# A change to a kernel

A Trainium2 kernel in Tile for eight cores. Each change is traced through the code before it is run; then its result is given, and at the end why.

## The inputs

From the reference program:

~~~python
D_MODEL = 1024
BATCH = 1
SEQ = 1024
DEPTH = 2
EPS_RMS = 1e-6
EPS_LN = 1e-5
CONV_K = 4
CHUNK = 128
SSD_HEADS = 16
SSD_HEAD_DIM = 64
D_SSD = SSD_HEADS * SSD_HEAD_DIM
SSD_GROUPS = 2
SSD_STATE = 64
XBC = D_SSD + 2 * SSD_GROUPS * SSD_STATE
SGU_GROUPS = 8
SGU_CH = 128
D_SGU = SGU_GROUPS * SGU_CH
IN_COLS = D_SSD + XBC + SSD_HEADS + 2 * D_SGU
MIX_OUT = D_SSD + D_SGU
LRU_WIDTH = D_MODEL
LRU_HEADS = 8
LRU_BW = LRU_WIDTH // LRU_HEADS
LRU_C = 8.0
MOE_GROUPS = 4
EXPERTS_PER_GROUP = 8
N_EXPERTS = MOE_GROUPS * EXPERTS_PER_GROUP
TOP_K = 2
D_EXPERT = 512
DISPATCH_BLOCK = 128
N_EVEN = (DEPTH + 1) // 2
N_ODD = DEPTH // 2
kernel_name = "hybrid_ssd_sgu_rglru_hmoe"
~~~

The reference program's inputs, by name, type and shape, before any split over the cores:

~~~text
x: bfloat16 [1, 1024, 1024]
norm_mix: bfloat16 [2, 1024]
norm_ffn: bfloat16 [2, 1024]
norm_final: bfloat16 [1024]
ev_w_in: bfloat16 [1, 1024, 4368]
ev_conv_w: bfloat16 [1, 4, 1280]
ev_conv_b: bfloat16 [1, 1280]
ev_dt_bias: bfloat16 [1, 16]
ev_a_log: bfloat16 [1, 16]
ev_d_skip: bfloat16 [1, 16]
ev_ssd_norm: bfloat16 [1, 1024]
ev_ln_v_g: bfloat16 [1, 1024]
ev_ln_v_b: bfloat16 [1, 1024]
ev_spatial_w: bfloat16 [1, 8, 128, 128]
ev_spatial_b: bfloat16 [1, 8, 128]
ev_w_out: bfloat16 [1, 2048, 1024]
od_w_in: bfloat16 [1, 1024, 2048]
od_conv_w: bfloat16 [1, 4, 1024]
od_conv_b: bfloat16 [1, 1024]
od_w_a: bfloat16 [1, 8, 128, 128]
od_b_a: bfloat16 [1, 1024]
od_w_i: bfloat16 [1, 8, 128, 128]
od_b_i: bfloat16 [1, 1024]
od_lam: bfloat16 [1, 1024]
od_w_out: bfloat16 [1, 1024, 1024]
moe_w_group: bfloat16 [2, 1024, 4]
moe_b_group: bfloat16 [2, 4]
moe_w_expert: bfloat16 [2, 1024, 32]
moe_b_expert: bfloat16 [2, 32]
moe_w1: bfloat16 [2, 32, 1024, 512]
moe_w3: bfloat16 [2, 32, 1024, 512]
moe_w2: bfloat16 [2, 32, 512, 1024]
~~~

## The kernel

This version passes the check below. Parts that the changes do not touch are left out, as marked.

~~~python
from contextlib import ExitStack
import concourse.bass as bass
from concourse import mybir
from concourse.kernels.custom_comms.mesh import (
    tile_mesh_allgather_device,
    tile_mesh_alltoall_device,
)
F32 = mybir.dt.float32
F16 = mybir.dt.float16
BF = mybir.dt.bfloat16
I32 = mybir.dt.int32
OP = mybir.AluOpType
AF = mybir.ActivationFunctionType
AX = mybir.AxisListType
RG = [list(range(8))]
ET = mybir.EngineType
SYNC = mybir.DependencyInfo(mybir.DependencyClass.Sync, mybir.DependencyReason.DATA)
DBG = None
C8 = ("core_a", "core_b", "hbm")
def input_shard_spec():
    last = (None, C8)
    return {
# ... lines 23 to 40 left out
SPREAD = (3,), (0, 1, 3)
class Ker:
    def __init__(self, tc, ins, outs):
        self.tc, self.nc, self.ins, self.out = tc, tc.nc, ins, outs[0]
        self.bulks = []
        self.after = None
    def hold(self, d):
        if self.after is not None:
            self.tc.add_manual_dep(d.ins, self.after, SYNC, reason="loads leave the queues to an exchange")
    def ag(self, out, in_):
        tile_mesh_allgather_device(self.tc, out, in_, "R p f -> S p R f", replica_groups=RG)
    def a2a(self, out, in_):
        tile_mesh_alltoall_device(self.tc, out, in_, "R p S f -> S p R f", replica_groups=RG)
    def dump(self, name, ap):
        if DBG is None:
            return
        t = self.nc.dram_tensor("dbg_" + name, list(ap.shape), ap.dtype)
        self.nc.sync.dma_start(out=t[:] if len(ap.shape) == 1 else t[:, :], in_=ap)
        DBG.append(name)
    def psA(self):
        return self.psum.tile([128, 1024], F32, name="psA", tag="A", bufs=2)
    def psB(self, shape=None, dt=F32):
        return self.psum.tile(shape or [128, 512], dt, name="psB", tag="B", bufs=4)
    def consts(self, pool):
        nc = self.nc
        self.ones16 = pool.tile([128, 128], F16, name="ones16")
        nc.vector.memset(self.ones16[:], 1.0)
        self.zero16 = pool.tile([1, 128], F16, name="zero16")
        nc.vector.memset(self.zero16[:], 0.0)
        self.onesb = pool.tile([128, 128], BF, name="onesb")
        nc.vector.memset(self.onesb[:], 1.0)
        ones32 = pool.tile([128, 128], F32, name="ones32")
        nc.vector.memset(ones32[:], 1.0)
        self.ones32 = ones32
        self.base = pool.tile([128, 3, 32], F32, name="base")
        self.offs = [], []
        for l in range(2):
            o = 0
            for e in range(4):
                n = 32 if e in SPREAD[l] else 128
                self.offs[l].append(o)
                nc.gpsimd.iota(self.base[:, l, :].rearrange("p (r e) -> p r e", e=4)[:, :, e], pattern=[[n, 8]], base=o,
# ... lines 83 to 87 left out
        self.pidx = pool.tile([128, 1], F32, name="pidx")
        nc.gpsimd.iota(self.pidx[:], pattern=[[1, 1]], base=0, channel_multiplier=1,
                       allow_small_or_imprecise_dtypes=True)
        self.tokid = pool.tile([128, 8], F16, name="tokid")
        nc.gpsimd.iota(self.tokid[:], pattern=[[128, 8]], base=0, channel_multiplier=1,
                       allow_small_or_imprecise_dtypes=True)
        self.thr = pool.tile([128, 7], F32, name="thr")
        nc.gpsimd.iota(self.thr[:], pattern=[[128, 7]], base=128, channel_multiplier=0,
                       allow_small_or_imprecise_dtypes=True)
        self.mhalf = pool.tile([128, 16], F32, name="mhalf")
        nc.vector.memset(self.mhalf[:], -0.5)
        self.id32 = pool.tile([128, 128], F32, name="id32")
        nc.gpsimd.affine_select(out=self.id32[:], in_=ones32[:], pattern=[[1, 128]], compare_op=OP.is_equal,
                                fill=0.0, base=0, channel_multiplier=-1)
        self.idb = pool.tile([128, 128], BF, name="idb")
        nc.vector.tensor_copy(out=self.idb[:], in_=self.id32[:])
        self.id16 = pool.tile([128, 128], F16, name="id16")
        nc.vector.tensor_copy(out=self.id16[:], in_=self.id32[:])
        self.tri32 = pool.tile([128, 128], F32, name="tri32")
        nc.gpsimd.affine_select(out=self.tri32[:], in_=ones32[:], pattern=[[1, 128]], compare_op=OP.is_ge,
                                fill=0.0, base=0, channel_multiplier=-1)
        self.tri16 = pool.tile([128, 128], F16, name="tri16")
        nc.vector.tensor_copy(out=self.tri16[:], in_=self.tri32[:])
        self.tris16 = pool.tile([128, 128], F16, name="tris16")
        nc.gpsimd.affine_select(out=self.tris16[:], in_=self.ones16[:], pattern=[[1, 128]], compare_op=OP.is_gt,
                                fill=0.0, base=0, channel_multiplier=-1)
        self.maskneg = pool.tile([128, 128], F32, name="maskneg")
        nc.vector.tensor_scalar(out=self.maskneg[:], in0=self.tri32[:], scalar1=1e30, scalar2=-1e30,
                                op0=OP.mult, op1=OP.add)
        self.iota16 = pool.tile([128, 128], F16, name="iota16")
        nc.gpsimd.iota(self.iota16[:], pattern=[[1, 128]], base=0, channel_multiplier=0,
                       allow_small_or_imprecise_dtypes=True)
    def vec(self, pool, name, src, n=1, eng=None):
        nc = self.nc
        b = pool.tile([128, n], BF, name=name + "_b")
        self.hold((eng or nc.scalar).dma_start(out=b[:], in_=src.rearrange("(k p) -> p k", p=128),
                                               allow_slow_non_contiguous=True))
        f = pool.tile([128, n], F32, name=name)
        (nc.vector if eng is None else nc.gpsimd).tensor_copy(out=f[:], in_=b[:])
        return f
    def row(self, pool, name, src, n, eng=None):
        b = pool.tile([128, n], BF, name=name)
        self.hold((eng or self.nc.scalar).dma_start(out=b[:], in_=src.unsqueeze(0).to_broadcast([128, n])))
        return b
    def rstd(self, pool, out, ssq, n, eps):
        nc = self.nc
        nc.vector.tensor_scalar(out=out, in0=ssq, scalar1=1.0 / n, scalar2=eps, op0=OP.mult, op1=OP.add)
        if out.shape[-1] > 16:
            nc.vector.reciprocal(out=out, in_=out)
            nc.scalar.activation(out=out, in_=out, func=AF.Sqrt)
        else:
            nc.gpsimd.tensor_tensor(out=out, in0=out, in1=self.mhalf[:, 0:out.shape[-1]], op=OP.pow)
    def mixer0(self, x1, WP):
        with self.tc.manual_schedule(engines={ET.PE, ET.Activation, ET.DVE, ET.SP}):
            return self.mixer0_ordered(x1, WP)
    def mixer0_ordered(self, x1, WP):
        nc, tc, ins = self.nc, self.tc, self.ins
        pid = nc.sync.partition_id()
        with tc.sbuf_pool(name="m0", bufs=1) as P:
            poolA, poolS = ExitStack(), ExitStack()
            A = poolA.enter_context(tc.sbuf_pool(name="m0a", bufs=1, side="right"))
            S = poolS.enter_context(tc.sbuf_pool(name="m0s", bufs=1))
            gm = self.vec(P, "gm", ins["norm_mix"][0, :], 8)
            xt = P.tile([128, 8, 1024], BF, name="xt", tag="t16")
# ... lines 152 to 154 left out
            win = A.tile([128, 8, 642], BF, name="win")
# ... lines 156 to 165 left out
            cw = P.tile([128, 2, 5], BF, name="cw")
            cwv = ins["ev_conv_w"][0].rearrange("k c -> c k")
            cbv = ins["ev_conv_b"][0, :].unsqueeze(1)
            cwb = P.tile([64, 1], BF, name="cwb")
# ... lines 170 to 176 left out
            alogb = P.tile([128, 2], BF, name="alog")
            nc.sync.dma_start(out=alogb[:], in_=ins["ev_a_log"][0, :].unsqueeze(0).to_broadcast([128, 2]))
            dtb = P.tile([128, 2], BF, name="dtb")
            nc.sync.dma_start(out=dtb[:], in_=ins["ev_dt_bias"][0, :].unsqueeze(0).to_broadcast([128, 2]))
            spw = P.tile([128, 128], BF, name="spw")
            nc.sync.dma_start(out=spw[:], in_=ins["ev_spatial_w"][0, 0])
            lnb2 = P.tile([1, 128], BF, name="lnb2")
            nc.sync.dma_start(out=lnb2[:], in_=ins["ev_ln_v_b"][0:1, :])
            spb2 = P.tile([1, 128], BF, name="spb2")
            nc.sync.dma_start(out=spb2[:], in_=ins["ev_spatial_b"][0])
            pv3 = P.tile([128, 3], BF, name="pv3")
# ... lines 188 to 195 left out
            woutg = P.tile([128, 8, 1024], BF, name="woutg")
            ws = [self.load_expert(0, 0, WP)]
            xown = P.tile([128, 1024], BF, name="xown")
# ... lines 199 to 202 left out
            xg = A.tile([128, 8, 1024], F16, name="xg")
            xl = A.tile([128, 8, 1024], F16, name="xl")
            sz = P.tile([128, 1024], F32, name="sz")
            rtok = P.tile([128, 8], F32, name="rtok")
            def proj(ps, c0, k, fine=True):
                xx = (xg, xl) if fine else (xg,)
                for i, xi in enumerate(xx):
                    for hf in range(2):
                        nc.tensor.matmul(ps[:, hf * 512:(hf + 1) * 512], lhsT=win[:, k, c0:c0 + 128],
                                         rhs=xi[:, k, hf * 512:(hf + 1) * 512], start=k + i == 0,
                                         stop=k == 7 and i == len(xx) - 1)
            def xpose(k):
                pt = self.psB([128, 8, 128], BF)
                for c in range(8):
                    nc.tensor.transpose(pt[:, c, :], xt[:, c, k * 128:(k + 1) * 128], self.idb[:])
                pf = pt[:].rearrange("p c t -> p (c t)")
                nc.scalar.mul(out=xg[:, k, :], in_=pf, mul=gm[:, k:k + 1])
                nc.vector.scalar_tensor_tensor(out=xl[:, k, :], in0=pf, scalar=gm[:, k:k + 1], in1=xg[:, k, :],
                                               op0=OP.mult, op1=OP.subtract)
            y2 = P.tile([128, 1024], F32, name="y2")[:]
            def ssq(c):
                if c % 2:
                    nc.vector.scalar_tensor_tensor(out=y2, in0=xt[:, c, :], scalar=1.0, in1=xt[:, c, :], op0=OP.mult,
                                                   op1=OP.mult, accum_out=rtok[:, c:c + 1])
                else:
                    nc.scalar.activation(out=sz[:], in_=xt[:, c, :], func=AF.Square, accum_out=rtok[:, c:c + 1])
# ... lines 229 to 239 left out
            wouts = P.tile([128, 8, 1024], BF, name="wouts", tag="t16")
# ... lines 241 to 243 left out
            cwf = P.tile([128, 2, 5], F32, name="cwf")
            nc.gpsimd.tensor_copy(out=cwf[:], in_=cw[:])
            cwbf = P.tile([64, 1], F32, name="cwbf")
            nc.gpsimd.tensor_copy(out=cwbf[:], in_=cwb[:])
            pvf = P.tile([128, 3], F32, name="pvf")
            nc.gpsimd.tensor_copy(out=pvf[:], in_=pv3[:])
            dskf, gsf, lng = pvf[:, 0:1], pvf[:, 1:2], pvf[:, 2:3]
            spw16 = P.tile([128, 128], F16, name="spw16")
            nc.gpsimd.tensor_copy(out=spw16[:], in_=spw[:])
            lnbf = P.tile([1, 128], F32, name="lnbf")
            nc.gpsimd.tensor_copy(out=lnbf[:], in_=lnb2[:])
            v = P.tile([128, 8, 128], F32, name="v")
            st = P.tile([128, 16], F32, name="st")
            dtr = P.tile([128, 8, 2], F32, name="dtr")
            def vdt(c):
                pv = self.psB([128, 130])
                for i, xx in enumerate((xg, xl)):
                    for k in range(8):
                        nc.tensor.matmul(pv[:], lhsT=xx[:, k, c * 128:(c + 1) * 128], rhs=win[:, k, 0:130],
                                         start=i + k == 0, stop=i + k == 8)
                return pv
            def vout(c, pv):
                nc.scalar.activation(out=v[:, c, :], in_=pv[:, 0:128], func=AF.Gelu_apprx_tanh,
                                     scale=rtok[:, c:c + 1], accum_out=st[:, 2 * c:2 * c + 1])
                nc.scalar.mul(out=dtr[:, c, :], in_=pv[:, 128:130], mul=rtok[:, c:c + 1])
                nc.scalar.activation(out=sz[:, c * 128:(c + 1) * 128], in_=v[:, c, :], func=AF.Square,
                                     accum_out=st[:, 2 * c + 1:2 * c + 2])
            pvs = [vdt(c) for c in range(2)]
            rst = S.tile([128, 1024], F32, name="rst")
# ... lines 273 to 281 left out
            cbc = S.tile([128, 1027], F32, name="cbc", tag="w4", bufs=3)
            pads = []
            for i in range(2):
                pd = S.tile([128, 1027], F32, name="pad%d" % i, tag="w4", bufs=3)
# ... lines 286 to 289 left out
            WT = P.tile([128, 128], BF, name="WT")
# ... lines 291 to 297 left out
            wrow = P.tile([1, 128], F32, name="wrow")
            nc.vector.tensor_copy(out=wrow[:], in_=prow[:])
            accs = (y2, cbc[:, 0:1024])
            def conv(i, k):
                pd, acc = pads[i], accs[i]
                if k == 0:
                    nc.vector.tensor_scalar(out=acc, in0=pd[:, 0:1024], scalar1=cwf[:, i, 0:1], scalar2=None,
                                            op0=OP.mult)
                else:
                    nc.vector.scalar_tensor_tensor(out=acc, in0=pd[:, k:k + 1024], scalar=cwf[:, i, k:k + 1], in1=acc,
                                                   op0=OP.mult, op1=OP.add)
# ... lines 309 to 315 left out
            BTm = P.tile([128, 128], F32, name="BTm")
# ... lines 317 to 320 left out
            sta = P.tile([128, 8, 16], F32, name="sta")
            self.ag(sta[:], st[:])
            dtv = P.tile([128, 16], F32, name="dtv")
            ab = P.tile([128, 16], F32, name="ab")
            dr = dtr[:].rearrange("p c h -> p (c h)")
            ea = P.tile([128, 2], F32, name="ea")
# ... lines 327 to 331 left out
            for k in range(3):
                conv(1, k)
            nc.vector.scalar_tensor_tensor(out=dtv[:], in0=dr, scalar=0.0, in1=ab[:], op0=OP.max, op1=OP.add)
            adt = P.tile([128, 16], F32, name="adt")
            nc.vector.scalar_tensor_tensor(out=adt[:].rearrange("p (c h) -> p c h", h=2),
                                           in0=dtv[:].rearrange("p (c h) -> p c h", h=2), scalar=-1.0,
                                           in1=ea[:].unsqueeze(1).to_broadcast([128, 8, 2]), op0=OP.mult, op1=OP.mult)
            adh = P.tile([128, 2, 16], F16, name="adh")
# ... lines 340 to 342 left out
            BT = S.tile([64, 1024], F32, name="BT")
            CT = S.tile([64, 1024], F32, name="CT")
# ... lines 345 to 347 left out
            u = P.tile([128, 1024], F32, name="u")
# ... lines 349 to 354 left out
            acs = P.tile([128, 16], F32, name="acs")
            nc.vector.tensor_copy(out=acs[:], in_=pac[:])
            E = S.tile([128, 16, 128], F32, name="E")
            eC = S.tile([64, 16, 128], F32, name="eC")
            alast = P.tile([128, 16], F32, name="alast")
            xtok = S.tile([128, 1027], F32, name="xtok", tag="w4", bufs=3)[:, 0:1024].rearrange("p (c d) -> p c d", c=8)
            btok = S.tile([128, 8, 64], F16, name="btok")
            vn = S.tile([128, 8, 128], F16, name="vn", tag="vnl0")
            vl = S.tile([128, 8, 128], F16, name="vl", tag="vnl1")
            mu = P.tile([128, 8], F32, name="mu")
            var = P.tile([128, 8], F32, name="var")
            def vstat():
                sts = P.tile([128, 8, 2], F32, name="sts")
                nc.vector.tensor_reduce(out=sts[:].rearrange("p c i -> p (c i)"),
                                        in_=sta[:].rearrange("p r k -> p k r"), axis=AX.X, op=OP.add)
                nc.vector.tensor_scalar(out=mu[:], in0=sts[:, :, 0], scalar1=1.0 / 1024, scalar2=None, op0=OP.mult)
                nc.vector.tensor_tensor(out=var[:], in0=mu[:], in1=mu[:], op=OP.mult)
                nc.vector.scalar_tensor_tensor(out=var[:], in0=sts[:, :, 1], scalar=1.0 / 1024, in1=var[:],
                                               op0=OP.mult, op1=OP.subtract)
                nc.vector.tensor_scalar(out=var[:], in0=var[:], scalar1=0.0, scalar2=1e-5, op0=OP.max, op1=OP.add)
                nc.gpsimd.tensor_tensor(out=var[:], in0=var[:], in1=self.mhalf[:, 0:8], op=OP.pow)
            def vnorm(c):
                nc.vector.tensor_scalar(out=v[:, c, :], in0=v[:, c, :], scalar1=mu[:, c:c + 1],
                                        scalar2=var[:, c:c + 1], op0=OP.subtract, op1=OP.mult)
            for q in range(4):
# ... lines 380 to 385 left out
                D = E[:, 4 * q:4 * q + 4, :]
# ... lines 387 to 408 left out
            wst = P.tile([128, 16], F32, name="wst")
            nc.vector.tensor_tensor(out=wst[:], in0=alast[:], in1=acs[:], op=OP.subtract)
            nc.scalar.activation(out=wst[:], in_=wst[:], func=AF.Exp)
            cd = P.tile([64, 16], F32, name="cd")
# ... lines 413 to 418 left out
            xw = S.tile([128, 16, 64], F16, name="xw", tag="w2")
            nc.vector.tensor_tensor(out=xw[:], in0=xtok.rearrange("p c (h d) -> p (c h) d", h=2),
                                    in1=wst[:].unsqueeze(2).to_broadcast([128, 16, 64]), op=OP.mult)
            Cs = S.tile([64, 8, 2, 128], F16, name="Cs")
# ... lines 423 to 425 left out
            H = S.tile([128, 1027], F32, name="H", tag="w4", bufs=3)[0:64, 0:1024].rearrange("p (c d) -> p c d", c=8)
# ... lines 427 to 436 left out
            G = E
            def gmul(q):
                for c in range(4):
                    for h in range(2):
                        j = (4 * q + c) * 2 + h
                        nc.vector.scalar_tensor_tensor(out=G[:, j, :], in0=E[:, j, :], scalar=dtv[:, j:j + 1],
                                                       in1=pcbs[q][:, c, :], op0=OP.mult, op1=OP.mult)
# ... lines 444 to 485 left out
            H16 = S.tile([128, 16, 64], F16, name="H16", tag="w2")[0:64].rearrange("p (c h) d -> p c (h d)", h=2)
# ... lines 487 to 490 left out
            LR = self.right.enter_context(tc.sbuf_pool(name="later", bufs=1, side="right"))
# ... lines 492 to 494 left out
            def outg(i):
                for k in range(8):
                    for hf in range(2):
                        mm = nc.tensor.matmul(pb[:, hf * 512:(hf + 1) * 512], lhsT=grcv[:, i, k, :],
                                              rhs=woutg[:, k, hf * 512:(hf + 1) * 512], start=k + i == 0,
                                              stop=k + i == 8)
                        if i == 1 and k + hf == 0:
                            ws.append(self.load_last(0, WLc, mm.ins.name))
                            self.after = mm.ins.name
                            later.append(self.mixer1_params(LR))
                            later.append(self.moe_params(LR, 1, nc.sync))
                            self.after = None
            yhv = S.tile([128, 1027], F32, name="yh", tag="w4", bufs=3)[:, 0:1024].bitcast(F16)
# ... lines 508 to 536 left out
            yrcv = [S.tile([128, 8, 128], F16, name="yrcv%d" % i, tag="vnl%d" % i) for i in range(2)]
            sqs = S.tile([128, 8, 1], F32, name="sqs")
            sqr = S.tile([128, 8, 1], F32, name="sqr")
            with tc.collective(replica_groups=RG, shared_outs=[t[:] for t in yrcv] + [sqr[:]], sems=3) as cc:
                incs = [cc.remote_dma_broadcast_einops(yrcv[i][:], yh[:, i], remote_sem=cc.sems[i],
                                                       rearrange="R p S f -> S p R f") for i in range(2)]
# ... lines 543 to 553 left out
            rs = P.tile([128, 1], F32, name="rs")
            nc.vector.tensor_reduce(out=rs[:], in_=sqr[:, :, 0], axis=AX.X, op=OP.add)
            self.rstd(P, rs[:], rs[:], 1024, 1e-6)
            pa = self.psA()
# ... lines 558 to 569 left out
    def mixer1_params(self, P):
        nc, ins = self.nc, self.ins
        pid = nc.sync.partition_id()
        win = P.tile([128, 8, 256], BF, name="win1")
# ... lines 574 to 576 left out
        wai = P.tile([128, 2, 128], BF, name="wai")
        self.hold(nc.sync.dma_start(out=wai[:, 0, :], in_=ins["od_w_a"][0, 0]))
        self.hold(nc.sync.dma_start(out=wai[:, 1, :], in_=ins["od_w_i"][0, 0]))
        pv = P.tile([128, 8], BF, name="pv1")
# ... lines 581 to 587 left out
    def warm(self, n, rhs):
        ps = self.psB()
        for i in range(n):
            self.nc.tensor.matmul(ps[:], lhsT=self.id16[:], rhs=rhs, start=True, stop=True)
    def mixer1(self, P0, x, params, mid):
        with self.tc.sbuf_pool(name="m1", bufs=1) as P:
            mid(0, None)
            with self.tc.manual_schedule(engines={ET.PE, ET.Activation, ET.DVE}):
                return self.mixer1_ordered(P, P0, x, params, mid)
    def mixer1_ordered(self, P, P0, x, params, mid):
        nc, tc = self.nc, self.tc
        win, wai, pv, g, wout, mp = params
        halves = [slice(0, 512), slice(512, 1024)]
        junk = P.tile([128, 1024], F32, name="junk1")
        rs2 = P.tile([128, 2], F32, name="rs2")
# ... lines 603 to 605 left out
        rs = P.tile([128, 1], F32, name="rs1")
        nc.vector.tensor_tensor(out=rs[:], in0=rs2[:, 0:1], in1=rs2[:, 1:2], op=OP.add)
        self.rstd(P, rs[:], rs[:], 1024, 1e-6)
        h = P.tile([128, 1024], F16, name="h1")
        hs_ = P.tile([128, 2, 512], F16, name="hTs")
# ... lines 611 to 616 left out
        hT = [P.tile([128, 8, 512], F16, name="hT%d" % i) for i in range(2)]
        with tc.collective(replica_groups=RG, shared_outs=[t[:] for t in hT], sems=2) as cc:
            incs = [cc.remote_dma_broadcast_einops(hT[i][:], hs_[:, i], remote_sem=cc.sems[i],
                                                   repeat="R p f -> S p R f") for i in range(2)]
# ... lines 621 to 623 left out
        pvf = P.tile([128, 8], F32, name="pvf1")
# ... lines 625 to 627 left out
        sp = P.tile([128, 1], F32, name="sp1")
# ... lines 629 to 631 left out
        nlam = P.tile([128, 1], F32, name="nlam")
        nc.vector.tensor_scalar(out=nlam, in0=lam, scalar1=-1.0, scalar2=0.0, op0=OP.mult, op1=OP.max)
        nc.vector.tensor_tensor(out=sp[:], in0=sp[:], in1=nlam, op=OP.add)
        tb = P.tile([128, 1], F32, name="tb1")
        nc.scalar.activation(out=tb[:], in_=sp[:], func=AF.Exp)
        c4 = P.tile([128, 2], F32, name="c4")
        nc.vector.tensor_scalar(out=c4[:, 0:1], in0=sp[:], scalar1=-4.0, scalar2=None, op0=OP.mult)
        nc.vector.tensor_scalar(out=c4[:, 1:2], in0=sp[:], scalar1=2.0, scalar2=None, op0=OP.mult)
        bah = P.tile([128, 2], F32, name="bah")
        nc.vector.tensor_scalar(out=bah[:, 0:1], in0=ba, scalar1=0.5, scalar2=None, op0=OP.mult)
        nc.vector.tensor_scalar(out=bah[:, 1:2], in0=bi, scalar1=0.5, scalar2=None, op0=OP.mult)
        dg = P.tile([128, 4, 128], F16, name="dg1")
# ... lines 644 to 646 left out
        wf = P.tile([128, 8, 36], F32, name="wf1")
        wg = self.router(P0, wf[:], mp)
        pad = P.tile([128, 1027], F16, name="pad1")
        nc.vector.memset(pad[:, 0:3], 0.0)
        hTv = [t[:].rearrange("p r (k t) -> p r k t", k=4) for t in hT]
        def proj(ps, c0, k, hf):
            return nc.tensor.matmul(ps[:, hf * 512:(hf + 1) * 512], lhsT=win[:, k, c0:c0 + 128],
                                    rhs=hTv[k // 4][:, 4 * hf:4 * hf + 4, k % 4, :], start=k == 0, stop=k == 7)
        px, pg = [self.psB() for _ in halves], self.psA()
        def projx(k, hf):
            return nc.tensor.matmul(px[hf][:], lhsT=win[:, k, 0:128], rhs=hTv[k // 4][:, 4 * hf:4 * hf + 4, k % 4, :],
                                    start=k == 0, stop=k == 7)
        for k in range(4):
# ... lines 660 to 670 left out
        F = {n: P.tile([128, 1024], F32, name=n + "1") for n in ("xr", "th", "ti", "a", "w", "gate", "hs")}
        xr16 = P.tile([128, 1024], F16, name="xr16")
        snd = P.tile([128, 8, 128], F16, name="snd1")
# ... lines 674 to 717 left out
        rcv = P.tile([128, 8, 128], F16, name="rcv1")
# ... lines 719 to 725 left out
        for s in halves:
            nc.vector.tensor_tensor(out=x[:, s], in0=x[:, s], in1=ps[:, s], op=OP.add)
        return wg
    def load_expert(self, layer, e, pool, after=None, parts=3):
        w = pool.tile([128, 12288], BF, name="wexp", tag="wexp")
        w1 = w[:, 0:4096].rearrange("p (k f) -> p k f", k=8)
        w3 = w[:, 4096:8192].rearrange("p (k f) -> p k f", k=8)
        w2 = w[:, 8192:12288].rearrange("p (k d) -> p k d", k=4)
        self.bulk(w1, self.ins["moe_w1"][layer, e].rearrange("(k p) f -> p k f", p=128), after)
        if parts == 3:
            self.load_rest(layer, e, (w1, w3, w2), after)
        return w1, w3, w2
    def load_last(self, layer, pool, after):
        w1 = pool.tile([128, 8, 512], BF, name="wl1", tag="wl1")
        self.bulk(w1[:], self.ins["moe_w1"][layer, 3].rearrange("(k p) f -> p k f", p=128), after)
        return [w1[:]]
    def last_rest(self, layer, pool, w, after3, after2):
        if len(w) == 1:
            w3 = pool.tile([128, 8, 512], BF, name="wl3", tag="wl3")
            self.bulk(w3[:], self.ins["moe_w3"][layer, 3].rearrange("(k p) f -> p k f", p=128), after3)
            w.append(w3[:])
        if after2 is not None:
            w2 = pool.tile([128, 4, 1024], BF, name="wl2", tag="wl2")
            self.bulk(w2[:], self.ins["moe_w2"][layer, 3].rearrange("(k p) d -> p k d", p=128), after2)
            w.append(w2[:])
    def load_rest(self, layer, e, w, after, parts=(1, 2)):
        for i in parts:
            self.bulk(w[i], self.ins["moe_w3" if i == 1 else "moe_w2"][layer, e].rearrange("(k p) f -> p k f", p=128),
                      after)
    def bulk(self, out, in_, after=None):
        d = self.nc.sync.dma_start(out=out, in_=in_)
        if len(self.bulks) > 1:
            self.tc.add_manual_dep(d.ins, self.bulks[-2], SYNC, reason="bulk loads in turn")
        self.bulks.append(d.ins.name)
        if after is not None:
            self.tc.add_manual_dep(d.ins, after, SYNC, reason="bulk loads leave the queues to an exchange")
    def moe_params(self, pool, layer, eng=None):
        nc, ins = self.nc, self.ins
        eng = eng or nc.scalar
        L = str(layer)
        gn = self.row(pool, "gffn" + L, ins["norm_ffn"][layer, :], 1024, eng)
        gp = pool.tile([128, 8], BF, name="gffp" + L)
        self.hold(eng.dma_start(out=gp[:], in_=ins["norm_ffn"][layer, :].rearrange("(k p) -> p k", p=128),
                                allow_slow_non_contiguous=True))
        wr = pool.tile([128, 8, 36], BF, name="wr" + L)
# ... lines 771 to 774 left out
        br = pool.tile([128, 36], BF, name="br" + L)
        self.hold(eng.dma_start(out=br[:, 0:4], in_=ins["moe_b_group"][layer, :].unsqueeze(0).to_broadcast([128, 4])))
        self.hold(eng.dma_start(out=br[:, 4:36], in_=ins["moe_b_expert"][layer, :].unsqueeze(0).to_broadcast([128, 32])))
        return gn, gp, wr, br
    def router(self, P, wf, params):
        nc = self.nc
        _, gp, wr, _ = params
        wg = P.tile([128, 8, 72], F16, name="wg")
        nc.vector.tensor_tensor(out=wf, in0=wr[:], in1=gp[:].unsqueeze(2).to_broadcast([128, 8, 36]), op=OP.mult)
        nc.vector.tensor_copy(out=wg[:, :, 0:36], in_=wf)
        nc.vector.tensor_tensor(out=wg[:, :, 36:72], in0=wf, in1=wg[:, :, 0:36], op=OP.subtract)
        return wg
    def select(self, P, pos16, tag, parts=1):
        sel = P.tile([128, 8, 128], F16, name="sel" + tag, bufs=2)
        n = 8 // parts
        for c in range(0, 8, n):
            self.nc.vector.tensor_tensor(out=sel[:, c:c + n], in0=self.iota16[:].unsqueeze(1).to_broadcast([128, n, 128]),
                                         in1=pos16[:, c:c + n].unsqueeze(2).to_broadcast([128, n, 128]), op=OP.is_equal)
        return sel
    def slots(self, P, sel, tag):
        nc = self.nc
        pi = self.psB([128, 1])
        for c in range(8):
            nc.tensor.matmul(pi[:], lhsT=sel[:, c, :], rhs=self.tokid[:, c:c + 1], start=c == 0, stop=c == 7)
        ix = P.tile([128, 1], I32, name="ix" + tag, bufs=4)
        nc.scalar.copy(out=ix[:], in_=pi[:])
        return ix
    def fetch(self, out, table, ix):
        return self.nc.gpsimd.indirect_dma_start(out=out, out_offset=None, in_=table,
                                          in_offset=bass.IndirectOffsetOnAxis(ap=ix, axis=0))
    def xpose(self, P, G, tag, copy=None):
        nc = self.nc
        pt = self.psB([128, 8, 128], F16)
        for k in range(8):
            nc.tensor.transpose(pt[:, k, :], G[:, k * 128:(k + 1) * 128], self.id16[:])
        xe = P.tile([128, 8, 128], F16, name="xe" + tag, bufs=2)
        (copy or nc.vector.tensor_copy)(out=xe[:], in_=pt[:])
        return xe
    def ffn(self, P, xe, w, Y, tag, fill=None, between=None):
        nc = self.nc
        w1, w3, w2 = w
        hid = P.tile([128, 4, 128], F16, name="hid" + tag, bufs=2)
        for q in range(2):
            pab = self.psB([128, 2, 256])
            for i, wi in enumerate((w1, w3)):
                for f in range(2):
                    ff = 2 * q + f
                    for k in range(8):
                        nc.tensor.matmul(pab[:, i, f * 128:(f + 1) * 128], lhsT=wi[:, k, ff * 128:(ff + 1) * 128],
                                         rhs=xe[:, k, :], start=k == 0, stop=k == 7)
            sl = P.tile([128, 256], F32, name="sl" + tag, bufs=2)
            nc.scalar.activation(out=sl[:], in_=pab[:, 0], func=AF.Silu)
            nc.vector.tensor_tensor(out=hid[:, 2 * q:2 * q + 2, :].rearrange("p f s -> p (f s)"), in0=sl[:],
                                    in1=pab[:, 1], op=OP.mult)
            if fill is not None:
                fill(q)
        if between is not None:
            between()
        for hf in range(2):
            py = self.psA()[:, 0:512]
            for f in range(4):
                nc.tensor.matmul(py, lhsT=hid[:, f, :], rhs=w2[:, f, hf * 512:(hf + 1) * 512], start=f == 0,
                                 stop=f == 3)
            if hf == 0:
                nc.scalar.copy(out=Y[0], in_=py)
            else:
                nc.vector.tensor_copy(out=Y[1], in_=py)
    def moe(self, layer, x, ws, params, first=None, mid=None):
        nc, tc, ins = self.nc, self.tc, self.ins
        L = str(layer)
        halves = [slice(0, 512), slice(512, 1024)]
        gn, gp, wr, br, wg = params
        hd = nc.dram_tensor("hd" + L, [1024, 1024], F16)
        offs, sp = self.offs[layer], SPREAD[layer]
        yd = [nc.dram_tensor("yd%s%d" % (L, i), [offs[4], 512], F16) for i in range(2)]
        yo = nc.dram_tensor("yo" + L, [1024, 1024], F16)
        with tc.sbuf_pool(name="moe" + L, bufs=1) as P:
            mall = P.tile([128, 8, 32], F16, name="mall")
            Z = [[P.tile([128, 2, 512], F16, name="Z%d%d" % (e, i)) if e in sp else None for i in range(2)] for e in range(4)]
# ... lines 854 to 856 left out
            with tc.collective(replica_groups=RG, shared_outs=[hd[:, :], mall[:]] + [t[:, :] for t in yd], sems=8) as cc:
                def send(i, out, src):
                    return cc.remote_dma_broadcast_einops(out, src, remote_sem=cc.sems[i], repeat="R p f -> S p R f")
                def post(i, out, src):
                    return cc.remote_dma_broadcast_einops(out, src, remote_sem=cc.sems[i],
                                                          rearrange="R (S a) w c -> S a w R c")
                front = ExitStack()
                front.enter_context(tc.manual_schedule(engines={ET.PE, ET.Activation, ET.DVE}))
                pidv = nc.vector.partition_id()
                junk = P.tile([128, 1024], F32, name="junk")
                rs2 = P.tile([128, 2], F32, name="rs2")
# ... lines 868 to 870 left out
                rs = P.tile([128, 1], F32, name="rs")
                nc.vector.tensor_tensor(out=rs[:], in0=rs2[:, 0:1], in1=rs2[:, 1:2], op=OP.add)
                self.rstd(P, rs[:], rs[:], 1024, 1e-6)
                xh = P.tile([128, 8, 128], F16, name="xh", tag="xh")
                xl = P.tile([128, 8, 128], F16, name="xl")
                pts = [self.psA()[:, 0:512] for _ in range(2)]
                pl = self.psB([128, 36])
                h16 = P.tile([128, 1024], F16, name="h16")
# ... lines 879 to 883 left out
                def normed(s):
                    nc.vector.scalar_tensor_tensor(out=h16[:, s], in0=x[:, s], scalar=rs[:], in1=gn[:, s],
                                                   op0=OP.mult, op1=OP.mult)
# ... lines 887 to 898 left out
                lg = P.tile([128, 36], F32, name="lg")
                nc.vector.scalar_tensor_tensor(out=lg[:], in0=pl[:], scalar=rs[:], in1=br[:], op0=OP.mult, op1=OP.add)
                gmx = P.tile([128, 1], F32, name="gmx")
                nc.vector.tensor_reduce(out=gmx[:], in_=lg[:, 0:4], axis=AX.X, op=OP.max)
                gneg = P.tile([128, 4], F32, name="gneg")
                nc.vector.tensor_scalar(out=gneg[:], in0=lg[:, 0:4], scalar1=gmx[:], scalar2=-1e30,
                                        op0=OP.is_lt, op1=OP.mult)
                el = P.tile([128, 32], F32, name="el")
# ... lines 907 to 909 left out
                m8 = P.tile([128, 8], F32, name="m8")
                nc.vector.max(out=m8[:], in_=el[:])
                m = P.tile([128, 32], F16, name="m")
                nc.vector.tensor_scalar(out=m[:], in0=el[:], scalar1=m8[:, 1:2], scalar2=None, op0=OP.is_ge)
# ... lines 914 to 919 left out
                mk = P.tile([128, 2, 32], F32, name="mk")
                nc.vector.tensor_scalar(out=mk[:, 0], in0=el[:], scalar1=m8[:, 0:1], scalar2=None, op0=OP.is_equal)
                nc.vector.tensor_tensor(out=mk[:, 1], in0=m[:], in1=mk[:, 0], op=OP.subtract)
                ngm = P.tile([128, 1], F32, name="ngm")
                nc.vector.tensor_scalar(out=ngm[:], in0=gmx[:], scalar1=-1.0, scalar2=None, op0=OP.mult)
                ge = P.tile([128, 4], F32, name="ge")
                pg = P.tile([128, 1], F32, name="pg")
                nc.scalar.activation(out=ge[:], in_=lg[:, 0:4], func=AF.Exp, bias=ngm[:], accum_out=pg[:])
                nc.vector.reciprocal(out=pg[:], in_=pg[:])
                ed = P.tile([128, 1], F32, name="ed")
                nc.vector.tensor_tensor(out=ed[:], in0=m8[:, 1:2], in1=m8[:, 0:1], op=OP.subtract)
                nc.scalar.activation(out=ed[:], in_=ed[:], func=AF.Exp)
                g = P.tile([128, 2], F32, name="g")
# ... lines 933 to 941 left out
                pos = P.tile([128, 4, 8], F16, name="pos")
# ... lines 943 to 950 left out
                for e in range(4):
                    ix = self.slots(P, self.select(P, pos[:, e, :], "", 1 if e else 2), "")
                    G = P.tile([128, 1024], F16, name="G%d" % e)
# ... lines 954 to 960 left out
                f1 = P.tile([128, 8, 32], F16, name="f1")
                nc.vector.tensor_scalar(out=f1[:], in0=pp[:], scalar1=128.0, scalar2=None, op0=OP.is_ge)
                nc.vector.scalar_tensor_tensor(out=f1[:], in0=pc[:], scalar=32.0, in1=f1[:], op0=OP.is_ge, op1=OP.max)
                mov = P.tile([128, 8, 32], F16, name="mov")
                nc.vector.tensor_tensor(out=mov[:], in0=f1[:], in1=mall[:], op=OP.mult)
                st = P.tile([128, 4, 8], F32, name="st")
# ... lines 967 to 969 left out
                dd = P.tile([128, 4, 8], F16, name="dd")
                nc.vector.tensor_scalar(out=dd[:], in0=st[:], scalar1=-1.0, scalar2=self.pidx[:, 0:1], op0=OP.mult,
                                        op1=OP.add)
                tab = P.tile([128, 5, 32], F32, name="tab")
                me = bass.ds(pidv, 1)
                nc.vector.tensor_copy(out=tab[:, 0], in_=pp[:, me, :].rearrange("p c e -> p (c e)"))
                pco = P.tile([128, 8, 4], F32, name="pco")
# ... lines 977 to 982 left out
                sil = P.tile([128, 1], F32, name="sil")
# ... lines 984 to 993 left out
                pf = P.tile([128, 4, 8], F16, name="pf")
# ... lines 995 to 998 left out
                mown = P.tile([128, 2, 32], F32, name="mown")
# ... lines 1000 to 1005 left out
                cnt = P.tile([128, 32], F32, name="cnt")
# ... lines 1007 to 1009 left out
                def spread(e, i):
                    for w in range(2):
                        pz = self.psA()[:, 0:512]
                        nc.tensor.matmul(pz, lhsT=sws[e][:, w].rearrange("p s a -> p (s a)"), rhs=Ys[e][i][:], start=True,
                                         stop=True)
                        if w == 0:
                            nc.scalar.copy(out=Z[e][i][:, w], in_=pz)
                        else:
                            nc.vector.tensor_copy(out=Z[e][i][:, w], in_=pz)
                    return post((2, 3, 4, 5 + 2 * i)[e], ydv[i][e], Z[e][i][:])
                incs = {}
                def step(e, q):
                    if q == 0:
                        sws.append(None)
                        if e in sp:
                            sws[e] = sw = P.tile([128, 2, 8, 16], F16, name="sw", bufs=2)
                            nc.vector.tensor_tensor(
                                out=sw[:].rearrange("p w s a -> p s w a"),
                                in0=self.iota16[:, 0:32].rearrange("p (w a) -> p w a", w=2).unsqueeze(1)
                                .to_broadcast([128, 8, 2, 16]),
                                in1=dd[:, e, :].unsqueeze(2).unsqueeze(3).to_broadcast([128, 8, 2, 16]), op=OP.is_equal)
# ... lines 1031 to 1035 left out
                for e in range(4):
                    Ys.append([P.tile([128, 512], F16, name="Y%d" % i, **(dict(tag="Y%d" % i, bufs=2) if e in sp else
# ... lines 1038 to 1049 left out
                self.extra(P, xo, ws)
                rounds = [nc.values_load(nbi[0:1, i:i + 1], min_val=0, max_val=28,
                                         skip_runtime_bounds_check_because="at most 28 blocks beyond the first")
                          for i in range(2)]
                with tc.manual_schedule(engines={ET.DVE, ET.Pool}):
                    for i, s in enumerate(halves):
                        cc.wait_inc(cc.sems[(5, 7)[i]], incs[3, i], acquire=[ydv[i][3]])
                        for k in range(2):
                            R = P.tile([128, 512], F16, name="R%d" % i, tag="Y%d" % i, bufs=2)
                            self.fetch(R[:], yd[i][:, :], ixm[k])
                            nc.vector.scalar_tensor_tensor(out=x[:, s], in0=R[:], scalar=wm[:, k:k + 1], in1=x[:, s],
                                                           op0=OP.mult, op1=OP.add)
            with tc.If(rounds[0] > 0):
                self.add_extra(P, x, yo, jk, jw, ixo)
                nc.vector.memset(self.jt[:], 1.0)
                with tc.For_i(0, rounds[1]):
                    self.overflow(P, x, ws, pf, hd, yo, nbo, jbo, jk, jw, ixo)
    def places(self, P, cnt, tab, mk, g, pidv):
        nc = self.nc
        jb, nb = tab[:, 3], tab[:, 4]
        c7 = P.tile([128, 32, 7], F32, name="c7")
        nc.vector.tensor_tensor(out=c7[:], in0=cnt[:].unsqueeze(2).to_broadcast([128, 32, 7]),
                                in1=self.thr[:].unsqueeze(1).to_broadcast([128, 32, 7]), op=OP.is_gt)
        nc.vector.tensor_reduce(out=nb, in_=c7[:], axis=AX.X, op=OP.add)
        yield
        jbv, nbv = (t.rearrange("p (r e) -> p r e", e=4) for t in (jb, nb))
# ... lines 1076 to 1078 left out
        tot = P.tile([128, 8], F32, name="tot")
        nc.vector.tensor_tensor(out=tot[:], in0=jbv[:, :, 3], in1=nbv[:, :, 3], op=OP.add)
        nbf = P.tile([128, 2], F32, name="nbf")
        nc.vector.tensor_reduce(out=nbf[:, 0:1], in_=tot[:], axis=AX.X, op=OP.max)
        nc.vector.tensor_scalar(out=nbf[:, 1:2], in0=nbf[:, 0:1], scalar1=-1.0, scalar2=0.0, op0=OP.add, op1=OP.max)
        nbi = P.tile([128, 2], I32, name="nbi")
        nc.vector.tensor_copy(out=nbi[:], in_=nbf[:])
        ob = P.tile([128, 2, 4], F32, name="ob")
# ... lines 1087 to 1089 left out
        tmp = P.tile([128, 4, 2, 32], F32, name="ptmp")
        sv = P.tile([128, 4, 2], F32, name="sv")
        nc.vector.tensor_tensor(out=tmp[:], in0=mk[:].unsqueeze(1).to_broadcast([128, 4, 2, 32]),
                                in1=tab[:, 0:4].unsqueeze(2).to_broadcast([128, 4, 2, 32]), op=OP.mult)
        nc.vector.tensor_reduce(out=sv[:], in_=tmp[:], axis=AX.X, op=OP.add)
        yield
        pk = sv[:, 0, :]
        inm = P.tile([128, 2], F32, name="inm")
        nc.vector.tensor_scalar(out=inm[:], in0=pk, scalar1=128.0, scalar2=None, op0=OP.is_lt)
        wm = P.tile([128, 2], F32, name="wm")
        nc.vector.tensor_tensor(out=wm[:], in0=g[:], in1=inm[:], op=OP.mult)
        im = P.tile([128, 2], F32, name="im")
        nc.vector.tensor_tensor(out=im[:], in0=pk, in1=inm[:], op=OP.mult)
        ixm = P.tile([128, 2], I32, name="ixm")
        nc.vector.tensor_tensor(out=ixm[:], in0=im[:], in1=sv[:, 1, :], op=OP.add)
        yield
        self.ff = P.tile([128, 4], F32, name="ff")
        nc.vector.scalar_tensor_tensor(out=self.ff[:], in0=jbo, scalar=0.0, in1=nbo, op0=OP.is_equal, op1=OP.mult)
        nc.vector.tensor_scalar(out=self.ff[:], in0=self.ff[:], scalar1=1.0, scalar2=None, op0=OP.min)
        self.ffi = P.tile([128, 5], I32, name="ffi")
        nc.vector.tensor_copy(out=self.ffi[:, 0:4], in_=self.ff[:])
        nc.vector.tensor_reduce(out=self.ffi[:, 4:5], in_=self.ff[:], axis=AX.X, op=OP.max)
        yield
        jw = P.tile([128, 2], F32, name="jw")
        nc.vector.tensor_tensor(out=jw[:], in0=g[:], in1=wm[:], op=OP.subtract)
        blk = P.tile([128, 2], F32, name="blk")
        b7 = P.tile([128, 2, 7], F32, name="b7")
        nc.vector.tensor_tensor(out=b7[:], in0=pk.unsqueeze(2).to_broadcast([128, 2, 7]),
                                in1=self.thr[:].unsqueeze(1).to_broadcast([128, 2, 7]), op=OP.is_ge)
        nc.vector.tensor_reduce(out=blk[:], in_=b7[:], axis=AX.X, op=OP.add)
        jk = P.tile([128, 2], F32, name="jk")
        nc.vector.scalar_tensor_tensor(out=jk[:], in0=blk[:], scalar=-1.0, in1=sv[:, 3, :], op0=OP.add, op1=OP.add)
        yield
        io = P.tile([128, 2], F32, name="io")
        nc.vector.scalar_tensor_tensor(out=io[:], in0=blk[:], scalar=-128.0, in1=pk, op0=OP.mult, op1=OP.add)
        ixo = P.tile([128, 2], I32, name="ixo")
        nc.vector.tensor_tensor(out=ixo[:], in0=io[:], in1=sv[:, 2, :], op=OP.add)
        self.jt = P.tile([128, 1], F32, name="jt")
        nc.vector.memset(self.jt[:], 0.0)
        self.yob = P.tile([128, 1024], F16, name="yob")
# ... lines 1130 to 1133 left out
    def filling(self, P, cnt, tab, mk, g, pidv, pos, hd):
        yield from self.places(P, cnt, tab, mk, g, pidv)
        yield from self.extra_rows(P, pos, hd)
    def extra_rows(self, P, pos, hd):
        nc = self.nc
        pe = P.tile([128, 4, 8], F32, name="pe")
        nc.vector.scalar_tensor_tensor(out=pe[:], in0=pos[:], scalar=-127.0,
                                       in1=self.ff[:].unsqueeze(2).to_broadcast([128, 4, 8]), op0=OP.add, op1=OP.mult)
        ps = P.tile([128, 8], F32, name="pes")
        nc.vector.tensor_reduce(out=ps[:], in_=pe[:].rearrange("p e c -> p c e"), axis=AX.X, op=OP.add)
        po = P.tile([128, 8], F16, name="pos1")
        nc.vector.tensor_scalar(out=po[:], in0=ps[:], scalar1=-1.0, scalar2=None, op0=OP.add)
# ... lines 1146 to 1148 left out
        G = P.tile([128, 1024], F16, name="oG", tag="xh")
        self.fetch(G[:], hd[:, :], ix[:])
        self.first_rows = G
    def extra(self, P, xo, ws):
        nc, tc = self.nc, self.tc
        def flag(e):
            return nc.values_load(self.ffi[0:1, e:e + 1], min_val=0, max_val=1, skip_runtime_bounds_check_because="a flag")
        with tc.If(flag(4) > 0):
            for e in range(4):
                with tc.If(flag(e) > 0):
                    self.ffn(P, xo, ws[e], (self.yob[:, 0:512], self.yob[:, 512:1024]), "")
    def add_extra(self, P, x, yo, jk, jw, ixo):
        nc = self.nc
        self.ag(yo[:, :].rearrange("(r p) d -> p r d", p=128), self.yob[:])
        w = P.tile([128, 2], F32, name="ow")
        nc.vector.scalar_tensor_tensor(out=w[:], in0=jk[:], scalar=self.jt[:], in1=jw[:], op0=OP.is_equal, op1=OP.mult)
        for k in range(2):
            R = P.tile([128, 1024], F16, name="oR%d" % k)
            self.fetch(R[:], yo[:, :], ixo[k])
            nc.vector.scalar_tensor_tensor(out=x[:], in0=R[:], scalar=w[:, k:k + 1], in1=x[:], op0=OP.mult, op1=OP.add)
    def overflow(self, P, x, ws, pos, hd, yo, nbo, jbo, jk, jw, ixo):
        nc, tc = self.nc, self.tc
        d = P.tile([128, 4], F32, name="od")
        f = P.tile([128, 4], F32, name="of")
        fi = P.tile([128, 4], I32, name="ofi")
# ... lines 1174 to 1177 left out
        for e in range(4):
            fe = nc.values_load(fi[0:1, e:e + 1], min_val=0, max_val=1, skip_runtime_bounds_check_because="a flag")
            with tc.If(fe > 0):
                po = P.tile([128, 8], F16, name="opos")
                nc.vector.tensor_scalar(out=po[:], in0=pos[:, e, :], scalar1=d[:, e:e + 1], scalar2=None, op0=OP.add)
                ix = self.slots(P, self.select(P, po[:], ""), "")
                G = P.tile([128, 1024], F16, name="oG1")
# ... lines 1185 to 1188 left out
    def final(self, x, g):
        nc, tc, ins = self.nc, self.tc, self.ins
        with tc.sbuf_pool(name="fin", bufs=1) as P:
            halves = [slice(0, 512), slice(512, 1024)]
            junk = P.tile([128, 1024], F32, name="junkf")
            rs2 = P.tile([128, 2], F32, name="rsf2")
# ... lines 1195 to 1197 left out
            rs = P.tile([128, 1], F32, name="rsf")
            nc.vector.tensor_tensor(out=rs[:], in0=rs2[:, 0:1], in1=rs2[:, 1:2], op=OP.add)
            self.rstd(P, rs[:], rs[:], 1024, 1e-6)
            o = [P.tile([128, 512], BF, name="o%d" % i) for i in range(2)]
            oall = [P.tile([128, 8, 512], BF, name="oall%d" % i) for i in range(2)]
            ov = self.out[0].rearrange("(r p) d -> p r d", p=128)
            with tc.collective(replica_groups=RG, shared_outs=[t[:] for t in oall], sems=2) as cc:
                incs = []
                for i, s in enumerate(halves):
# ... lines 1207 to 1214 left out
    def run(self):
        tc = self.tc
        with tc.psum_pool(name="ps", bufs=1) as self.psum, tc.sbuf_pool(name="keep", bufs=1) as K, \
# ... lines 1218 to 1220 left out
            x = K.tile([128, 1024], F32, name="xres")
            ws, mp, WL, later = self.mixer0(x, WP)
            self.dump("x1", x[:])
            with tc.sbuf_pool(name="late", bufs=1) as LP:
                gf = []
                wout = LP.tile([128, 8, 1024], BF, name="wout1")
# ... lines 1227 to 1247 left out
                def first(after):
                    self.load_rest(1, 2, ws[2], after)
                    ws.append(self.load_last(1, WL[3], after))
# ... lines 1251 to 1253 left out
def kernel(tc, ins, outs):
    Ker(tc, ins, outs).run()
~~~

## The check

Each version is built for the chip and then run in the instruction-level simulator with its race detector on. The run must end, and the outputs must be finite and agree with the reference within bounds. A version can fail by a data race, a semaphore race, a deadlock, NaN or inf, wrong values, a read of memory that it has not written, or a refusal by the build. The simulator fills memory that was never written with NaN and refuses most reads of bytes that still belong to an earlier tile. Tile gives a tile its slot at its first write; tiles of one tag take their slots in the order in which the code first writes them, while other ready work may be reordered; a deadlock over slots is found when the kernel is built.

## Change 1, to the kernel above

~~~diff
--- before.py
+++ after.py
@@ -38,7 +38,7 @@
         "od_b_i": last,
         "od_lam": last,
     }
-SPREAD = (3,), (0, 1, 3)
+SPREAD = (3,), (3,)
 class Ker:
     def __init__(self, tc, ins, outs):
         self.tc, self.nc, self.ins, self.out = tc, tc.nc, ins, outs[0]
@@ -1106,9 +1106,10 @@
         self.ff = P.tile([128, 4], F32, name="ff")
         nc.vector.scalar_tensor_tensor(out=self.ff[:], in0=jbo, scalar=0.0, in1=nbo, op0=OP.is_equal, op1=OP.mult)
         nc.vector.tensor_scalar(out=self.ff[:], in0=self.ff[:], scalar1=1.0, scalar2=None, op0=OP.min)
-        self.ffi = P.tile([128, 5], I32, name="ffi")
-        nc.vector.tensor_copy(out=self.ffi[:, 0:4], in_=self.ff[:])
-        nc.vector.tensor_reduce(out=self.ffi[:, 4:5], in_=self.ff[:], axis=AX.X, op=OP.max)
+        fx = P.tile([128, 4], F32, name="fx")
+        self.ffi = P.tile([128, 1], I32, name="ffi")
+        nc.vector.tensor_tensor(out=fx[:], in0=self.ff[:], in1=self.iota16[:, 1:5], op=OP.mult)
+        nc.vector.tensor_reduce(out=self.ffi[:], in_=fx[:], axis=AX.X, op=OP.add)
         yield
         jw = P.tile([128, 2], F32, name="jw")
         nc.vector.tensor_tensor(out=jw[:], in0=g[:], in1=wm[:], op=OP.subtract)
@@ -1151,11 +1152,10 @@
         self.first_rows = G
     def extra(self, P, xo, ws):
         nc, tc = self.nc, self.tc
-        def flag(e):
-            return nc.values_load(self.ffi[0:1, e:e + 1], min_val=0, max_val=1, skip_runtime_bounds_check_because="a flag")
-        with tc.If(flag(4) > 0):
+        v = nc.values_load(self.ffi[0:1, 0:1], min_val=0, max_val=4, skip_runtime_bounds_check_because="an expert or none")
+        with tc.If(v > 0):
             for e in range(4):
-                with tc.If(flag(e) > 0):
+                with tc.If(v == e + 1):
                     self.ffn(P, xo, ws[e], (self.yob[:, 0:512], self.yob[:, 512:1024]), "")
     def add_extra(self, P, x, yo, jk, jw, ixo):
         nc = self.nc
~~~

### Trace

1. The diff, hunk by hunk.
   - `SPREAD` for layer 1 goes from `(0, 1, 3)` to `(3,)`. It reaches `self.offs[1]`, `self.base[:, 1, :]`, the row count of `yd`, the `Z` tiles, the tags of the `Y` tiles, and `sws`.
   - In `places`, `ffi` shrinks from [128, 5] to [128, 1] I32. A new tile `fx` [128, 4] F32 appears. A copy and a max-reduce become a multiply by `iota16[:, 1:5]` and an add-reduce.
   - In `extra`, up to five loads of flags become one load `v`, and the inner test becomes `v == e + 1`.

2. Offsets of layer 1. The line is `n = 32 if e in SPREAD[l] else 128`, and each expert has `pattern=[[n, 8]]`, so eight ranks.
   - Before: e=0 takes 256 rows, e=1 256, e=2 1024, e=3 256, in all 1792.
   - After: e=0 starts at 0, e=1 at 1024, e=2 at 2048, e=3 at 3072, and the total is 3072 + 256 = 3328.
   - Layer 0 already has exactly this tuple. The increment of `o` and the append of the total stand in left-out lines of `consts`. `yd` is sized by `offs[4]` of its own layer.
   - The largest row is 3327. `base`, `tab` and `sv` are F32 and `ixm` is I32, so it is exact. The gathers read within `yd[i][:, :]`.

3. `Z` and `sws`. `Z[e][i]` is None unless `e in sp`. Could a None be indexed for e=0 or e=1 in layer 1? `spread(e, i)` subscripts both `sws[e]` and `Z[e][i]`. Its call sites lie in left-out lines. The function is the same for both layers and takes `sp = SPREAD[layer]`; with layer 0's tuple it already meets None for e=0, 1, 2. In the visible `step`, `sws.append(None)` runs for every e, and the build of `sw` is guarded by `if e in sp`. The printed lines index no None for an expert outside the tuple.

4. Space and slots for `Y`. Removing `Z` for two experts frees 2 experts × 2 halves × 2 × 512 × 2 bytes = 8192 bytes a partition. A `Y` tile is 512 × 2 = 1024 bytes; if e=0 and e=1 each get two private ones, that costs 4096 bytes. The keyword for the else branch is left out, so this is a bound, but the balance falls. Tag `Y0` with `bufs=2` now holds the `Y` of e=3 and then the two `R` tiles of the tail, in that order. The first `R` takes the free slot; the second needs the slot of expert 3's `Y`, whose last visible reader is the matmul in `spread`, issued before the tail. That matmul does not depend on `R`, so no cycle forms.

5. Semaphores. The index is `(2, 3, 4, 5 + 2 * i)[e]`, and `sems=8`. For e=0 both halves use semaphore 2, for e=3 they use 5 and 7. The visible tail wait is `cc.wait_inc(cc.sems[(5, 7)[i]], incs[3, i], acquire=[ydv[i][3]])`. Expert 3 stays spread, so its `incs[3, i]` is produced as before. The sends and waits for e=0, 1 now follow the unspread path in left-out lines of `step` and the loop after it; nothing printed separates layer 1 from layer 0 there.

6. Overflow semantics with the new tuple. `f1` joins `pp >= 128` with `pc >= 32` for all 32 experts, spread or not. An unspread expert therefore keeps the stricter limit it already has in layer 0. Moved tokens stay counted through `mov`. No printed line makes the limit depend on `sp`, so the routing stays consistent.

7. The new encoding. `ff[e]` is 1 where `jbo == 0` and `nbo > 0`, after the `min` with 1. Can two experts be flagged, so that the sum names a third? For instance, flags at e=0 and e=1 would give 3. `tot` is `jbv[:, :, 3] + nbv[:, :, 3]`, the total of blocks on a rank, which makes `jb` a running count before each expert; its computation is left out. With nb = (0, 2, 1, 0), jb is (0, 0, 2, 3): only e=1 has both jb 0 and nb > 0. A later expert with blocks has a positive jb. So at most one flag is set.

8. The values. `iota16` is an iota of step 1, base 0, `channel_multiplier=0`, so columns 1 to 4 hold 1, 2, 3, 4 on every partition, written in `consts` long before. First trip: `ff` = (1,0,0,0) gives 1; a middle one, (0,1,0,0), gives 2; the last, (0,0,0,1), gives 4; none gives 0. These are exact in F32, and the conversion to I32 is of whole numbers.

9. Legality of the two instructions. `fx` is F32 from an F32 and an F16 input, both in SBUF and both starting at partition 0, so the two inputs share a quadrant; the Trainium skill's page on VectorE names differing quadrants as the hang. Four elements along the free axis reduce to [128, 1], matching `ffi[:]`. Does an additive reduce into I32 trip a check? The skill's page on DVE state rejects int32 for the accumulator-read instruction, and this is a plain `tensor_reduce` with no accumulator output. Its output has 4 bytes per element, and the replaced max-reduce wrote I32 too. Whether the builder counts I32 as low precision for an add is not shown; this remains the main risk.

10. Ordering around `fx`. The multiply and the reduce are neighbours on VectorE, and the reduce reads what the multiply wrote. The skill warns that program order alone does not make that safe on VectorE. `fx` is a pool tile, so Tile records the dependence and emits the wait. `self.ff` is still read by `extra_rows`, unchanged, and the number of `yield`s is the same.

11. The load and the branches. `v` is read from `ffi[0:1, 0:1]`, its only element, with bounds 0 and 4; the tracked write to `ffi` precedes it. For e=0..3 the tests are v == 1..4, and the outer test v > 0. Exactly one body runs when v > 0, as one flag did before. The body's `ffn` writes `yob` and does not touch `ffi`. The printed lines compare loaded values only with `>`; equality on such a value is a condition of the same kind, but its handling is not printed. No printed reader uses `ffi[:, 4:5]` any more.

12. Weighing. No printed access loses its ordering, and the layer-1 layout becomes the one layer 0 already runs. The riskiest new access is the add-reduce from `fx` into I32 `ffi`: tracked tiles order it, and one non-zero term of at most 4 makes it exact. A build refusal of that reduce is the leading alternative. The forecast is a pass.

Verdict before the run: it passes the check (chance of passing: 64 in 100).

### Result

The version was refused by the build.

~~~text
ValueError: Not accumulating in float32! This might be a precision bug. Fix or silence `with nc.allow_low_precision(reason=...):`
~~~

## Trying a fix

Step 9 found this fault. The message "Not accumulating in float32!" fits the new OP.add reduce of `fx` into I32 `self.ffi`. At most one entry of `fx` is non-zero (step 7), so OP.max, which the kernel already used into I32, gives the same number without accumulating.

~~~diff
--- before.py
+++ after.py
@@ -1110,5 +1110,5 @@
         self.ffi = P.tile([128, 1], I32, name="ffi")
         nc.vector.tensor_tensor(out=fx[:], in0=self.ff[:], in1=self.iota16[:, 1:5], op=OP.mult)
-        nc.vector.tensor_reduce(out=self.ffi[:], in_=fx[:], axis=AX.X, op=OP.add)
+        nc.vector.tensor_reduce(out=self.ffi[:], in_=fx[:], axis=AX.X, op=OP.max)
         yield
         jw = P.tile([128, 2], F32, name="jw")
~~~

The reduce keeps its shapes and dtypes and no longer sums; the replaced kernel built a max-reduce into I32. The values stay 0 to 4, exact, and no tile is added. The other printed add-reduces write F32. What the refusal may have hidden is the test `v == e + 1`, the only equality on a loaded value, and the unspread layout of layer 1 in left-out lines. Both look sound, so a pass is more likely than not. Chance of passing: 74 in 100.

The patched version passed the check.

The run confirms that the build accepts the max-reduce into I32 and that `v == e + 1` and layer 1's new layout pass in this check; the patched version was not run on a chip. It cures the fault, with no ordering added and nothing given up. That max equals the sum rests on step 7, whose `jb` is computed in left-out lines. The forecast's "Both look sound" partly guessed at left-out lines too. No other printed line needs mending.

## Why change 1 failed

The rule is that an additive reduce must accumulate in float32 unless low precision is explicitly allowed. It comes from the builder's message. The replaced line reduced into I32 as well and passed: its `op=OP.max` protected it, since a max sums nothing. The sum itself would have been exact, so no wrong number was being cured.

On a chip. The build refuses this version, so no program exists and nothing reaches a chip.

The trace in hindsight. Step 9 reached the place and let it go. It asked "Does an additive reduce into I32 trip a check?", then leaned on "the replaced max-reduce wrote I32 too", which is no evidence for an add, and on the int32 rejection of accumulator reads, a different instruction. It left the question as "not shown", and step 12 forecast a pass with this refusal as the leading alternative.

The printed code offered a comparison: the add-reduces into `nb`, `sv`, `blk`, `ps` and `rs` all go to F32 tiles, and `nbi` gets its integers from a separate `nc.vector.tensor_copy(out=nbi[:], in_=nbf[:])`. The only printed reduce into I32 was a max. That pattern was a hint, not a proof.

Step 7 already held what the patched version uses: with at most one flag set, the maximum of `fx` names the same expert as its sum. The equality test that step 11 left open was accepted as well.

To carry over. When a change turns a max-reduce into an add-reduce, or adds one, check that the output tile is F32. For an integer result, sum into F32 and convert with a separate copy, or use a max where at most one term is non-zero and none is negative; this builder refuses the direct integer sum unless it stands under `nc.allow_low_precision(reason=...)`, as its message says.
